# A change to a kernel

A Trainium2 kernel in Tile. Each change is traced through the code before it is run; then its result is given, and at the end why.

## The inputs

From the reference program:

~~~python
D_MODEL = 1024
BATCH = 1
SEQ = 1024
DEPTH = 2
PLE_DIM = 256
MIX_WIDTH = D_MODEL
N_GROUPS_MIX = 4
GROUP_WIDTH = MIX_WIDTH // N_GROUPS_MIX
BLOCK = 128
MLA_HEADS = 4
MLA_Q_RANK = 256
MLA_KV_RANK = 128
MLA_NOPE = 64
MLA_ROPE = 32
MLA_V = GROUP_WIDTH // MLA_HEADS
ROPE_THETA = 10000.0
HY_WIDTH = GROUP_WIDTH
HY_ORDER = 2
HY_EMB = 33
HY_BANDS = (HY_EMB - 1) // 2
HY_FILTER_HIDDEN = 64
HY_FAST_DECAY = 0.3
HY_SLOW_DECAY = 1.5
HY_TARGET = 1e-2
SWA_HEADS = 4
SWA_KV_HEADS = 2
SWA_HEAD_DIM = GROUP_WIDTH // SWA_HEADS
SWA_WINDOW = 128
SSD_D_INNER = GROUP_WIDTH
SSD_HEAD_DIM = 64
SSD_HEADS = SSD_D_INNER // SSD_HEAD_DIM
SSD_GROUPS = 2
SSD_STATE = 128
SSD_CHUNK = BLOCK
D_FF = 2816
SHORT_CONV = 3
LN_EPS = 1e-5
RMS_EPS = 1e-6
NEG_INF = -1e30
ALPHA = (2.0 * DEPTH) ** 0.25
BETA = (8.0 * DEPTH) ** -0.25
IN_WIDTH = sum(IN_SPLITS)
IN_OFFSETS = [int(v) for v in np.cumsum(IN_SPLITS)[:-1]]
kernel_name = "hybrid_parallel_group_encoder"
~~~

The reference program's inputs, by name, type and shape:

~~~text
x: float32 [1, 1024, 1024]
p: float32 [2, 1, 1024, 256]
emb_ln_g: float32 [1024]
emb_ln_b: float32 [1024]
w_in: float32 [2, 1024, 2728]
mla_q_norm: float32 [2, 256]
mla_kv_norm: float32 [2, 128]
mla_w_uq: float32 [2, 256, 384]
mla_w_ukv: float32 [2, 128, 512]
hy_conv_w: float32 [2, 3, 768]
hy_conv_b: float32 [2, 768]
hy_f_w1: float32 [2, 33, 64]
hy_f_b1: float32 [2, 64]
hy_f_freq: float32 [2, 64]
hy_f_w2: float32 [2, 64, 64]
hy_f_b2: float32 [2, 64]
hy_f_w3: float32 [2, 64, 1024]
hy_bias: float32 [2, 2, 256]
swa_sink: float32 [2, 4]
ssd_conv_w: float32 [2, 3, 768]
ssd_conv_b: float32 [2, 768]
ssd_dt_bias: float32 [2, 2, 4]
ssd_a_log: float32 [2, 2, 4]
ssd_d: float32 [2, 2, 4]
mix_norm_g: float32 [2, 1024]
w_out: float32 [2, 1024, 1024]
ln1_g: float32 [2, 1024]
ln1_b: float32 [2, 1024]
ffn_w_gate: float32 [2, 1024, 2816]
ffn_w_up: float32 [2, 1024, 2816]
ffn_conv_w: float32 [2, 3, 2816]
ffn_conv_b: float32 [2, 2816]
ffn_w_down: float32 [2, 2816, 1024]
ln2_g: float32 [2, 1024]
ln2_b: float32 [2, 1024]
ple_w_proj: float32 [2, 256, 1024]
ple_w_gate: float32 [2, 1024, 1024]
ple_b_gate: float32 [2, 1024]
ln3_g: float32 [2, 1024]
ln3_b: float32 [2, 1024]
~~~

## The kernel

This version passes the check below. Parts that the changes do not touch are left out, as marked.

~~~python
import math
from contextlib import ExitStack, contextmanager
import numpy as np
import concourse.bass as bass
import concourse.tile as tile
from concourse import mybir
from concourse._compat import with_exitstack
F32 = mybir.dt.float32
F32R = mybir.dt.float32r
AF = mybir.ActivationFunctionType
ALU = mybir.AluOpType
AX = mybir.AxisListType
PSUM = bass.MemoryType.PSUM
DRAM = bass.MemoryType.DRAM
RIGHT = "right"
# ... lines 16 to 18 left out
LN_EPS, RMS_EPS = 1e-5, 1e-6
# ... lines 20 to 25 left out
T_CQ, T_CKV, T_HY, T_SQ, T_SK, T_SV, T_Z, T_X, T_B, T_C = 0, 2, 3, 9, 11, 12, 13, 15, 17, 19
# ... lines 27 to 29 left out
def interleave(*flows):
    live = [[g, 0, n] for g, n in flows]
    while live:
        f = min(live, key=lambda f: f[1] / f[2])
        try:
            next(f[0])
            f[1] += 1
        except StopIteration:
            live.remove(f)
# ... lines 39 to 53 left out
class Trunk:
    def __init__(self, ctx, tc, t):
        self.ctx, self.tc, self.nc, self.t = ctx, tc, tc.nc, t
    def pool(self, st, name, bufs=1, **kw):
        return st.enter_context(self.tc.tile_pool(name=name, bufs=bufs, **({} if "space" in kw else {"reuse_waits": "tile"}), **kw))
# ... lines 59 to 80 left out
    def mm(self, out, terms):
        n = len(terms)
        for i, (a, b) in enumerate(terms):
            ins = self.nc.tensor.matmul(out, a, b, start=i == 0, stop=i == n - 1)
        return ins.ins
# ... lines 86 to 88 left out
    def one(self, dt=F32):
        return self.ps1.tile([128, 512], dt, name="ps", tag="ps")
# ... lines 91 to 108 left out
    def to_x(self, x, h, tt, pair=False):
# ... lines 110 to 112 left out
        ps = [p2[:, kg * 512:(kg + 1) * 512] if pair else self.one() for kg in range(2)]
        for k in range(8):
            self.nc.tensor.transpose(ps[k // 4][:, k % 4 * 128:k % 4 * 128 + 128], h[:, k * 128:(k + 1) * 128], self.ident)
# ... lines 116 to 131 left out
    def layer_norm(self, h, gb, eps=None, first=None):
        nc = self.nc
        st = first or self.ln_half(h, 0)
# ... lines 135 to 139 left out
        rs = self.sm.tile([128, 1], F32, name="rs")
        nc.gpsimd.tensor_tensor(rs, mv[:, 1:2], self.eps_ln if eps is None else eps, op=ALU.add)
        nc.gpsimd.tensor_tensor(rs, rs, self.mhalf, op=ALU.pow)
        nc.gpsimd.tensor_tensor(nb, nb, rs, op=ALU.mult)
        def scale():
            self.act(h, h, AF.Identity, scale=rs, bias=nb)
# ... lines 146 to 154 left out
        return scale, affine
    def ln_half(self, h, i, st=None):
        if st is None:
            st = self.sm.tile([128, 2, 6], F32, name="st")
        self.nc.vector.bn_stats(st[:, i, :], h[:, i * 512:(i + 1) * 512])
        return st
    def constants(self):
        nc, t = self.nc, self.t
        cp = self.pool(self.ctx, "cst")
        self.ident = cp.tile([128, 128], F32, name="ident")
        nc.sync.dma_start(self.ident, t["c_ident"])
# ... lines 166 to 171 left out
        one = cp.tile([128, 1], F32, name="ones")
        nc.vector.memset(one, 1.0)
        self.ones = one.to_broadcast([128, 128])
# ... lines 175 to 180 left out
        self.zero = cp.tile([128, 1], F32, name="zero")
        nc.vector.memset(self.zero, 0.0)
# ... lines 183 to 213 left out
    def embed(self, mu):
        self.hres = self.dram.tile([T, D], F32, name="hres0")
        x = self.new_x()
        with ExitStack() as st:
# ... lines 218 to 224 left out
            for tt, h in enumerate(hs):
                scale, affine = self.layer_norm(h, gb)
                scale()
# ... lines 228 to 246 left out
    def filters(self, l):
        nc, t, pp = self.nc, self.t, self.pp[l]
        with ExitStack() as st:
# ... lines 250 to 254 left out
            with ExitStack() as s0:
# ... lines 256 to 267 left out
                for i, w in enumerate((w1, w2)):
                    pre = f0.tile([64, T], F32, name="pre")
                    for hf in range(2):
                        ps = self.one()
# ... lines 272 to 288 left out
            for n in range(2):
# ... lines 290 to 294 left out
                for tt in range(8):
# ... lines 296 to 299 left out
                    ps = self.one()
                    pv = ps.rearrange("p (d c) -> p d c", d=2)
                    for d, src in enumerate((s, sr)):
                        self.mm(pv[:, d], [(src[:, cs], w[:, n, d, :]) for w in wv])
# ... lines 304 to 310 left out
                for q, hi, lo in self.bruun(f2, fl(km), fl(kp), 256):
                    fm = self.load_f(f2, "c_fwd", q)
                    kt = f2.tile([128, 2, 256], F32, name="kt")
                    ps = self.one()
                    for j in range(2):
                        self.mm(ps[:, j * 256:(j + 1) * 256], [x for k in range(2) for x in self.p3(
# ... lines 317 to 365 left out
    def conv_fft(self, l, n, pool, z, feature_major, out):
# ... lines 367 to 374 left out
        def spectrum(q, hi, lo):
# ... lines 376 to 378 left out
            zs = self.one()
            for j in range(2):
                self.mm(zs[:, j * 256:(j + 1) * 256], [x for k in range(2) for x in self.p3(
# ... lines 382 to 401 left out
        st = {}
        def inverse(q, ph, pl):
            gm = self.load_f(pool, "c_inv", q)
            os = self.one()
            for j in range(2):
# ... lines 407 to 411 left out
                self.mm(os[:, j * 256:(j + 1) * 256], terms)
# ... lines 413 to 423 left out
            else:
# ... lines 425 to 431 left out
                self.act(B(w, 2, 1), B(d, 1, 1), scale=-1.0 / bt)
                self.act(B(w, 3, 1), B(d, 0, 1), scale=1.0 / bt)
# ... lines 434 to 446 left out
                        self.tt(B(p, 2, 2), B(p, 2, 2), B(qq, 2, 2), ALU.subtract)
                        self.tt(B(ym, 0, 2), B(ym, 0, 2), B(qq, 0, 2), ALU.add, nc.gpsimd)
                        self.tt(B(ym, 2, 2), B(ym, 2, 2), B(qq, 2, 2), ALU.add, nc.gpsimd)
                        self.tt(B(p, 0, 2), B(p, 0, 2), B(qq, 0, 2), ALU.subtract)
                    self.stt(B(ym, 2 * i, 2), B(p, src, 2), c, B(ym, 2 * i, 2), ALU.mult, ALU.add)
        ahead = None
        for q, hi, lo in self.bruun(pool, z, z, 256):
            nxt = spectrum(q, hi, lo)
            if ahead is not None:
                inverse(*ahead)
            ahead = nxt
            yield
        inverse(*ahead)
        out["y"] = st["ym"]
    def in_start(self, l, tile_i):
        if tile_i is None:
            raw = self.wp.tile([128, 8, 64], F32, name="wraw", tag="wraw", bufs=2)
            self.nc.sync.dma_start(raw, self.t["w_krdt"][l])
            w = self.wp.tile([128, 8, 2, 64], F32R, name="wh", tag="whl", bufs=4)
            self.split(w[:, :, 0], w[:, :, 1], raw, self.nc.gpsimd)
        else:
            w = self.load_w(self.t["w_in"][l, tile_i], [128, 8, 128])
        return w, self.two()
    def in_half(self, x, w, ps, hf):
        c0 = hf * 512
        if not isinstance(w, tuple):
            return self.hl_products(ps[:, c0:c0 + 512], [(w[:, k], self.xcol(x[0], k, c0, 512), self.xcol(x[1], k, c0, 512))
                                                         for k in range(8)])
        return self.mm(ps[:, c0:c0 + 512], [t for k in range(8) for t in self.p3(
            w[0][:, k, :], w[1][:, k, :], self.xcol(x[0], k, c0, 512), self.xcol(x[1], k, c0, 512))])
    def in_proj(self, l, x, tile_i):
        w, ps = self.in_start(l, tile_i)
        for hf in range(2):
            self.in_half(x, w, ps, hf)
            if hf == 0:
                yield
        return ps
    def conv3(self, out, ps, cw):
        self.act(out, ps, AF.Identity, scale=cw[:, 1:2], bias=cw[:, 3:4])
        self.stt(out[:, 1:T], ps[:, 0:T - 1], cw[:, 0:1], out[:, 1:T], ALU.mult, ALU.add)
        self.stt(out[:, 0:T - 1], ps[:, 1:T], cw[:, 2:3], out[:, 0:T - 1], ALU.mult, ALU.add)
    def mixers(self, l, x, mu, late, st0):
        nc, t, pp, tc = self.nc, self.t, self.pp[l], self.tc
        dr = lambda n, s: self.dram.tile(s, F32, name=f"{n}{l}")
        yd = [dr(f"y{g}", [128, 2, T]) for g in range(4)]
        x2d, zd = dr("x2", [128, 2, T]), dr("z", [128, 2, T])
        qd, kd, vd, cd = dr("sq", [128, 2, T]), dr("sk", [128, T]), dr("sv", [128, T]), dr("cq", [128, 3, T])
        xbc = [dr(n, [128, 2, T]) for n in ("xs", "bs", "cs")]
        res, sw = {}, ExitStack()
        ss = self.sm.tile([128, 4, 8], F32, name="ss")
        def scalars(su, ps):
            kd40 = self.wp.tile([40, T], F32, name="wraw", tag="wraw", bufs=2)
            self.act(kd40, ps[64:104])
            self.tt(kd40, kd40, ps[0:40], ALU.add)
            pt = self.one()
            ptv = pt[:, 0:320].rearrange("p (a b) -> p a b", b=40)
            for k in range(8):
                nc.tensor.transpose(ptv[:, k, :], kd40[:, k * 128:(k + 1) * 128], self.ident[0:40, 0:40])
            kr = mu.tile([128, 8, 32], F32, name="kr")
            krt = su.tile([128, 8, 32], F32, name="krt")
            v4 = lambda a: a.rearrange("p a (b c) -> p a b c", b=2)
            self.tt(v4(kr), v4(ptv[:, :, 0:32]), self.rope[:, 0], ALU.mult)
            self.tt(v4(krt), v4(ptv[:, :, 0:32])[:, :, ::-1, :], self.rope[:, 1], ALU.mult)
            self.tt(kr, kr, krt, ALU.add)
            res["kr"] = kr
            res["scal"] = self.ssd_scalars(l, su, ptv[:, :, 32:40])
        def plain(pr, ti, dst=None, func=AF.Copy):
            ps = yield from self.in_proj(l, x, ti)
            cv = pr.tile([128, T], F32, name="cv")
            self.act(cv, ps, func)
            if dst is not None:
                nc.sync.dma_start(dst, cv)
            return cv
        def rank_norm(pr, cvs, k0):
            n = len(cvs)
            for hf in range(2):
                cs = slice(hf * 512, (hf + 1) * 512)
                sq = pr.tile([128, 512], F32, name="csq", bufs=1)
                self.act(sq, cvs[0][:, cs], AF.Square)
                if n == 2:
# ... lines 527 to 533 stand in the diff
            for j, cv in enumerate(cvs):
                nc.sync.dma_start(cd[:, k0 + j], cv)
        def proj(pr, su, head, v, x1):
            scalars(su, head[0][1])
            yield
            def conv(ti, c0, ps=None, silu=False):
                if ps is None:
                    ps = yield from self.in_proj(l, x, ti)
                cv = pr.tile([128, T], F32, name="cv")
                self.conv3(cv, ps, pp[:, c0:c0 + 4])
                if silu:
                    self.act(cv, cv, AF.Silu)
                return cv
            def ssd_in(i, ps=None):
                cv = yield from conv(T_X + i, C_SSDC + 4 * i, ps, True)
                nc.sync.dma_start(xbc[i // 2][:, i % 2], cv)
            def turn(cv, i):
                dst = (v, x1)[i // 2]
                for hf in range(2):
                    pt = self.one()
                    for j in range(4):
                        c0 = (hf * 4 + j) * 128
                        nc.tensor.transpose(pt[:, j * 128:(j + 1) * 128], cv[:, c0:c0 + 128], self.ident)
                    self.act(dst[:, hf * 4:hf * 4 + 4, (i % 2) * 128:(i % 2) * 128 + 128],
                             pt.rearrange("p (j c) -> p j c", j=4))
            yield from ssd_in(0, head[1][1])
            yield
            for i in range(6):
                cv = yield from conv(T_HY + i, C_HYC + 4 * i)
                if i >= 4:
                    nc.sync.dma_start(x2d[:, i - 4, :], cv)
                else:
                    turn(cv, i)
                yield
            for i in range(1, 6):
                yield from ssd_in(i)
                yield
            yield from plain(pr, T_SV, vd)
            yield
            yield from plain(pr, T_SK, kd)
            yield
            for i in range(2):
                yield from plain(pr, T_SQ + i, qd[:, i])
                yield
            ckv = yield from plain(pr, T_CKV)
            yield
            rank_norm(pr, [ckv], 2)
            cq = [(yield from plain(pr, T_CQ))]
            yield
            cq.append((yield from plain(pr, T_CQ + 1)))
            yield
            rank_norm(pr, cq, 0)
            for i in range(2):
                yield from plain(pr, T_Z + i, zd[:, i], AF.Silu)
                yield
        def hyena(st, v, x1):
            yield from self.filters(l)
            hy = self.pool(st, f"hy{l}", 2)
            flat = lambda a: a.rearrange("p a c -> p (a c)")
            o = {}
            yield from self.conv_fft(l, 0, hy, flat(v), False, o)
            for i in range(4):
                cs = slice(i * 512, (i + 1) * 512)
                self.tt(flat(v)[:, cs], o["y"][:, cs], flat(x1)[:, cs], ALU.mult, nc.gpsimd if i % 2 else nc.vector)
            x2 = hu.tile([128, 2, T], F32, name="x2", tag="x1")
            nc.sync.dma_start(x2, x2d)
            for _ in range(3):
                yield
            yield from self.conv_fft(l, 1, hy, flat(v), True, o)
            for hf in range(2):
                cs = slice(hf * 512, (hf + 1) * 512)
                self.tt(x2[:, :, cs], x2[:, :, cs], o["y"][:, :, cs], ALU.mult, nc.gpsimd if hf else nc.vector)
                nc.sync.dma_start(yd[1][:, :, cs], x2[:, :, cs])
                yield
        su = None
        with ExitStack() as ssu:
            with ExitStack() as st:
                head = [self.in_start(l, i) for i in (None, T_X)]
                for hf in range(2):
                    for h in head:
                        ins = self.in_half(x, *h, hf)
                    if hf == 0 and late:
                        late(ins)
                su = self.pool(ssu, f"su{l}", side=RIGHT)
                hu = self.pool(st, f"hu{l}")
# ... lines 619 to 625 stand in the diff
            with ExitStack() as st:
                mc = self.pool(st, f"mc{l}", 2)
                interleave((self.ssd(l, st, res["scal"], xbc, zd, yd[3]), 44), (self.swa(l, w2, yd[2], qd, kd, vd), 32),
                           (self.mla_keys(l, mc, m1, att, cd, res["kr"]), 50))
            sw.close()
        rows, ahead = {}, {}
        def out_ahead():
            for _ in range(28):
                yield
            rows[1] = self.out_weights(l, 1, self.wp)
            for hf in range(2):
                ahead[hf] = y = self.wp.tile([128, 2, 512], F32, name="wraw", tag="wraw", bufs=2)
                nc.sync.dma_start(y, yd[1][:, :, hf * 512:(hf + 1) * 512])
                yield
                sq = m2.tile([128, 2, 512], F32, name="sq", bufs=1)
                sums = self.squares(ss, 1, hf, [y[:, j] for j in range(2)], [sq[:, j] for j in range(2)])
                yield
                sums()
        with ExitStack() as sa:
# ... lines 645 to 663 stand in the diff
            nc.tensor.matmul(pb[:, j * 128:(j + 1) * 128], m[:, j:j + 1].to_broadcast([128, 128]), self.ident, start=True, stop=True)
        return pb
    def squares(self, ss, g, hf, y, sq):
# ... lines 667 to 673 stand in the diff
        bc = lambda c: pp[:, c:c + 8].unsqueeze(1).to_broadcast([128, 8, 8])
        xx, e, z, z2, dt, A = (new(n) for n in ("s_x", "s_e", "s_z", "s_z2", "s_dt", "s_A"))
        self.tt(xx, dtr, bc(C_DTB), ALU.add)
        self.act(e, xx, AF.Abs)
        self.act(e, e, AF.Exp, scale=-1.0)
        nc.vector.tensor_scalar(z, e, 2.0, None, op0=ALU.add)
        nc.vector.reciprocal(z, z)
        self.tt(z, z, e, ALU.mult)
        self.tt(z2, z, z, ALU.mult)
        nc.vector.tensor_scalar(dt, z2, 2.0 / 17, 2.0 / 15, op0=ALU.mult, op1=ALU.add)
        for k in (13, 11, 9, 7, 5, 3, 1):
            self.tt(dt, dt, z2, ALU.mult)
            nc.vector.tensor_scalar(dt, dt, 2.0 / k, None, op0=ALU.add)
        self.tt(dt, dt, z, ALU.mult)
        self.stt(dt, xx, 0.0, dt, ALU.max, ALU.add)
        ea = mu.tile([128, 8], F32, name="s_ea")
        self.act(ea, pp[:, C_ALOG:C_ALOG + 8], AF.Exp)
        self.stt(A, dt, -1.0, ea.unsqueeze(1).to_broadcast([128, 8, 8]), ALU.mult, ALU.mult)
        acs, w, dec = new("s_acs"), new("s_w"), new("s_dec")
        ps = self.one()
        pv = ps[:, 0:128].rearrange("p (i c j) -> p i c j", i=2, c=8)
        for d in range(2):
            nc.tensor.matmul(pv[:, 0, :, d * 4:d * 4 + 4], self.tri[:, d, :], A[:, :, d * 4:d * 4 + 4], start=True, stop=True)
        nc.tensor.matmul(pv[:, 1], self.ones, A, start=True, stop=True)
        self.act(acs, pv[:, 0])
        self.tt(w, pv[:, 1], acs, ALU.subtract)
        self.act(w, w, AF.Exp)
        self.tt(w, w, dt, ALU.mult)
        self.act(dec, pv[:, 1], AF.Exp)
        dsum = mu.tile([128, 2], F32, name="dsum")
        self.tt(dsum, pp[:, C_D:C_D + 2], pp[:, C_D + 2:C_D + 4], ALU.add)
        eacs = new("s_eacs")
        self.act(eacs, acs, AF.Exp)
        nc.vector.tensor_scalar(acs, acs, -1.0, None, op0=ALU.mult)
        return dt, A, acs, w, dec, dsum, eacs
    def ssd(self, l, ss, scal, xbc, zd, yd):
        nc = self.nc
        dt, A, nacs, w, dec, dsum, eacs = scal
        res = {}
        for j in range(3):
            pair = self.xp.tile([128, 2, T], F32, name="xbc", tag="X")
            for g in range(2):
                nc.sync.dma_start(pair[:, g], xbc[j][:, g])
                res[j, g] = pair[:, g]
        s2 = self.pool(ss, f"sq{l}", 2)
        prev, xt = [], []
        for g in range(2):
            prev.append(self.xp.tile([128, 8, 2, 128], F32, name="prev", tag="X"))
            xt.append(self.xp.tile([128, 2, 8, 128], F32R, name="xt", tag="X"))
        for g in range(2):
            nc.gpsimd.memset(prev[g][:, 0, 0, :], 0.0)
            nc.gpsimd.memset(prev[g][:, 7, 1, :], 0.0)
        def jv(a, c, g, n):
            return a[:, c, :].rearrange("p (d h) -> p d h", d=2)[:, :, 2 * g:2 * g + 2].unsqueeze(3).to_broadcast([128, 2, 2, n])
        def states(c, g):
            cs = slice(c * 128, (c + 1) * 128)
            xT, BT = res[0, g], res[1, g]
            pt = self.one()
            nc.tensor.transpose(pt[:, 0:128], xT[:, cs], self.ident)
            nc.tensor.transpose(pt[:, 128:256], BT[:, cs], self.ident)
            yield
            bt = [s2.tile([128, 128], F32R, name=f"bt{i}", bufs=3) for i in range(2)]
            self.act(xt[g][:, 0, c], pt[:, 0:128])
            self.act(bt[0], pt[:, 128:256])
            self.tt(xt[g][:, 1, c], pt[:, 0:128], r(xt[g][:, 0, c]), ALU.subtract)
            self.tt(bt[1], pt[:, 128:256], r(bt[0]), ALU.subtract)
            xd = s2.tile([128, 2, 2, 64], F32, name="xd")
            xv = pt[:, 0:128].rearrange("p (h d) -> p h d", h=2).unsqueeze(1)
            self.tt(xd, xv.to_broadcast([128, 2, 2, 64]), jv(w, c, g, 64), ALU.mult)
            yield
            xh = [s2.tile([128, 256], F32R, name=f"xd{i}") for i in range(2)]
            self.split(*xh, xd.rearrange("p d h c -> p (d h c)"), nc.gpsimd)
            yield
            ps = self.one()
            self.mm(ps[:, 0:256], self.p3(bt[0], bt[1], xh[0], xh[1]))
            yield
            if c:
                self.act(prev[g][:, c - 1, 1, :], ps[:, 128:256])
            for h in range(2):
                hs = slice(h * 64, h * 64 + 64)
# ... lines 754 to 765 left out
        def output(c, g):
# ... lines 767 to 771 left out
            bc = self.one()
# ... lines 773 to 785 left out
            ph = [s2.tile([128, 256], F32R, name=f"pr{i}") for i in range(2)]
# ... lines 787 to 790 left out
            pc = self.one()
            self.mm(pc[:, 0:128], self.p3(bh[0], bh[1], ch[0], ch[1]))
            self.mm(pc[:, 256:512], self.p3(ch[0], ch[1], ph[0], ph[1]))
# ... lines 794 to 804 left out
            py = self.one()
            nc.tensor.transpose(py[:, 256:384], yo[:, 0].rearrange("p h x -> p (h x)"), self.ident)
# ... lines 807 to 809 left out
            self.mm(py[:, 0:256], self.p3(xt[g][:, 0, c], xt[g][:, 1, c], wh[0], wh[1]))
# ... lines 811 to 827 left out
        for hf in range(2):
# ... lines 829 to 841 left out
    def mla_keys(self, l, mc, m1, att, cd, kr):
# ... lines 843 to 853 left out
        def key(tt):
            cs = slice(tt * 128, (tt + 1) * 128)
            ps = self.one()
            self.mm(ps, self.p3(ck[0][:, cs], ck[1][:, cs], wkv[0], wkv[1]))
# ... lines 858 to 864 left out
            pt = self.one()
            for h in range(4):
                nc.tensor.transpose(pt[0:96, h * 128:(h + 1) * 128], ks[:, h, :], self.ident)
# ... lines 868 to 878 left out
    def mla(self, l, m2, att, yd):
# ... lines 880 to 887 left out
        def query(tt):
            cs = slice(tt * 128, (tt + 1) * 128)
            ps = self.one()
            self.mm(ps[:, 0:384], [z for k in range(2) for z in self.p3(cn[0][:, k, cs], cn[1][:, k, cs], wq[0][:, k, :], wq[1][:, k, :])])
# ... lines 892 to 901 left out
            pt = self.one()
            for h in range(4):
                nc.tensor.transpose(pt[0:96, h * 128:(h + 1) * 128], qs[:, h, :], self.ident)
# ... lines 905 to 909 left out
        def scores(u):
# ... lines 911 to 914 left out
            for kh in range(2):
                ks_ = slice(kh * 512, (kh + 1) * 512)
                self.mm(s[:, ks_], self.p3(qt[0][:, hs], qt[1][:, hs], kT[0][h // 2][0:96, h % 2, ks_], kT[1][h // 2][0:96, h % 2, ks_]))
# ... lines 918 to 922 left out
            self.act(P, s, AF.Exp, scale=sc, bias=mx, accum_out=sm)
# ... lines 924 to 927 left out
        def probs(u, P):
# ... lines 929 to 933 left out
            for kh in range(2):
                pt = self.one()
                for j in range(4):
                    c0 = (kh * 4 + j) * 128
                    nc.tensor.transpose(pt[:, j * 128:(j + 1) * 128], P[:, c0:c0 + 128], self.ident)
                self.split(hi[:, kh * 4:kh * 4 + 4, o], lo[:, kh * 4:kh * 4 + 4, o], pt.rearrange("p (j q) -> p j q", j=4))
        def values(u):
            qp, h, _ = u
            hi, lo = PT.pop((qp, h))
            po = self.one()
# ... lines 944 to 963 left out
    def swa(self, l, w2, yd, qd, kd, vd):
# ... lines 965 to 969 left out
        for hf in range(2):
            pt = self.one()
            for j in range(4):
                c0 = (hf * 4 + j) * 128
                nc.tensor.transpose(pt[:, j * 128:(j + 1) * 128], raw[:, c0:c0 + 128], self.ident)
            hl = [V[:, hf * 4:hf * 4 + 4, :, i].rearrange("p j g d -> p (j g) d") for i in range(2)]
            self.split(*hl, pt.rearrange("p (j d) -> p j d", j=8))
        for kv in range(2):
# ... lines 978 to 989 left out
            for j in range(2):
                a, b = half[j], half[1 - j]
                self.act(Q[j][a], raw[a], scale=0.125)
                self.stt(Q[j][b], raw[a], 0.125, r(Q[j][a]), ALU.mult, ALU.subtract)
            yield
            def block(n):
# ... lines 996 to 1004 left out
                for h in range(2):
                    ps.append(p2[:, h * 512:(h + 1) * 512])
                    self.mm(ps[h][:, 0:nk * 128], [(Q[h][:, qs], KH[:, k0 * 128:k1 * 128]), (Q[h][:, qs], KL[:, k0 * 128:k1 * 128])])
                yield
                for h in range(2):
                    s = w2.tile([128, 384], F32, name="ws", tag=f"ws{h}", bufs=3)[:, 0:nk * 128]
                    nc.vector.tensor_tensor_reduce(out=s, in0=ps[h][:, 0:nk * 128], in1=ab[:, h, o0:o0 + nk * 128], scale=1.0,
                                                   scalar=pp[:, c0 + h:c0 + h + 1], op0=ALU.add, op1=ALU.max,
                                                   accum_out=mx[:, h:h + 1])
# ... lines 1014 to 1017 left out
                for h in range(2):
                    self.act(S[h], S[h], AF.Exp, bias=mx[:, h:h + 1], accum_out=sm[:, h:h + 1])
# ... lines 1020 to 1024 left out
                for h in range(2):
                    nc.gpsimd.tensor_tensor(dg[:, h], self.ident, sm[:, h:h + 1].to_broadcast([128, 128]), op=ALU.mult)
# ... lines 1027 to 1036 left out
                po = self.one()
# ... lines 1038 to 1046 left out
    def out_weights(self, l, g, pool):
        out = []
        for k in (2 * g, 2 * g + 1):
# ... lines 1050 to 1054 left out
            self.act(hl[0], raw, scale=gain)
# ... lines 1056 to 1058 left out
    def out_proj(self, l, st, yd, ss, w, ahead):
        nc, t = self.nc, self.t
        hp = self.pool(st, f"hp{l}", 8, side=RIGHT)
        with ExitStack() as so:
# ... lines 1063 to 1066 left out
            rs = self.sm.tile([128, 4, 8], F32, name="rsg")
            def features(yn, g, hf, y=None):
# ... lines 1069 to 1074 left out
                if not summed:
                    sq = sp.tile([128, 2, 512], F32, name="sq", bufs=4)
                    return self.squares(ss, g, hf, [y[:, j] for j in range(2)], [sq[:, j] for j in range(2)])
            def scales(g):
                nc.vector.tensor_scalar(rs[:, g, :], ss[:, g, :], ALPHA ** 2 / 256, ALPHA ** 2 * RMS_EPS, op0=ALU.mult, op1=ALU.add)
                nc.gpsimd.tensor_tensor(rs[:, g, :], rs[:, g, :], self.mhalf.to_broadcast([128, 8]), op=ALU.pow)
            def product(tt, g, yn):
                ts = slice((tt % 4) * 128, (tt % 4) * 128 + 128)
                for oh in range(2):
                    os_ = slice(oh * 512, (oh + 1) * 512)
                    ps = self.one()
                    ins = self.mm(ps, [z for j in range(2) for z in self.p3(
                        yn[0][tt // 4][:, 2 * (g // 2) + j, ts], yn[1][tt // 4][:, 2 * (g // 2) + j, ts],
                        w[g][j][0][:, os_], w[g][j][1][:, os_])])
                    if g or oh == 0:
                        self.stt(H[tt][:, os_], ps, rs[:, g, tt:tt + 1], H[tt][:, os_], ALU.mult, ALU.add)
                    else:
                        tmp = sp.tile([128, 512], F32, name="tmp")
                        self.act(tmp, ps, scale=rs[:, g, tt:tt + 1])
# ... lines 1094 to 1147 left out
    def blocks(self, todo, j):
        sl = slice(j * 128, (j + 1) * 128)
        for h, ps, _ in todo:
            for k in range(4):
                self.nc.tensor.transpose(ps[:, k * 128:(k + 1) * 128], h[:, k * 128:(k + 1) * 128], self.ident)
# ... lines 1153 to 1214 left out
    def gate_up(self, l, H, hp, x, fd):
        nc, t, pp = self.nc, self.t, self.pp[l]
        add, sub = ALU.add, ALU.subtract
        with ExitStack() as st:
# ... lines 1219 to 1231 left out
            def product(w, b):
                ps = self.one()
                wh, wl = [w[:, i].rearrange("p (k m) -> p k m", k=4) for i in range(2)]
                self.mm(ps, [z for k in range(4) for z in self.p3(wh[:, k], wl[:, k], b[0][:, k], b[1][:, k])])
# ... lines 1236 to 1289 left out
            for j in range(4):
# ... lines 1291 to 1301 left out
                self.blocks([(h0[:, b], self.one(), B["t4"])], j)
# ... lines 1303 to 1306 left out
    def down(self, l, fd, H, end, ed):
        nc, t, pp = self.nc, self.t, self.pp[l]
        with ExitStack() as st:
# ... lines 1310 to 1312 left out
            def products(ch, ff, dn):
# ... lines 1314 to 1320 left out
                for t2 in range(0, 8, 2):
                    todo = [(self.one(), tt, oh) for tt in (t2, t2 + 1) for oh in range(2)]
# ... lines 1323 to 1350 left out
    def ple_proj(self, l, pool, big, ed):
        nc, t = self.nc, self.t
        wq = [self.load_w(t["ple_w_proj"][l, k * 128:(k + 1) * 128, :], [128, D]) for k in range(2)]
        def prepare(tt):
            pr = pool.tile([128, 256], F32, name="pr")
            nc.sync.dma_start(pr, t["p"][l, tt * 128:(tt + 1) * 128, :])
            pt = self.one()
            for k in range(2):
                nc.tensor.transpose(pt[:, k * 128:(k + 1) * 128], pr[:, k * 128:(k + 1) * 128], self.ident)
# ... lines 1360 to 1363 left out
        for tt in range(8):
# ... lines 1365 to 1368 left out
            for oh in range(2):
                os_ = slice(oh * 512, (oh + 1) * 512)
                pq = self.one()
                self.mm(pq, [z for k in range(2) for z in self.p3(
# ... lines 1373 to 1376 left out
    def ple(self, l, x, H, ed, late, end):
        nc, t = self.nc, self.t
        xh, xl = x
        with ExitStack() as st:
# ... lines 1381 to 1385 left out
            for oh in range(2):
# ... lines 1387 to 1392 left out
                with self.in_order(*[E.DVE, E.Activation, E.Pool][:3 * oh]):
                    for tt in range(8):
                        e = p2.tile([128, 512], F32, name="e2")
                        nc.sync.dma_start(e, ed[:, tt, os_])
                        pg = self.one()
                        if oh == 0 and tt in (1, 3):
                            late(tt // 2)
                        ins = self.mm(pg, [z for k in range(8) for z in self.p3(
# ... lines 1401 to 1413 left out
def _constants():
    f = np.float32
    c = {"c_ident": np.eye(128, dtype=f)}
    u = np.triu(np.ones((128, 128), f))
# ... lines 1418 to 1514 left out
~~~

## The check

Each version is built for the chip and then run in the instruction-level simulator with its race detector on. The run must end, and the outputs must be finite and agree with the reference within bounds. A version can fail by a data race, a semaphore race, a deadlock, NaN or inf, wrong values, a read of memory that it has not written, or a refusal by the build. The simulator fills memory that was never written with NaN and refuses most reads of bytes that still belong to an earlier tile. Tile gives a tile its slot at its first write; tiles of one tag take their slots in the order in which the code first writes them, while other ready work may be reordered; a deadlock over slots is found when the kernel is built.

## Change 1, to the kernel above

~~~diff
--- before.py
+++ after.py
@@ -527,7 +527,7 @@
                     s1 = self.one()
                     self.act(s1, cvs[1][:, cs], AF.Square)
                     self.tt(sq, sq, s1, ALU.add)
-                rs = self.inv_rms([sq], 128 * n)
+                rs = self.inv_rms(sq, 128 * n)
                 for j, cv in enumerate(cvs):
                     k = C_GQ + k0 + j
                     self.stt(cv[:, cs], cv[:, cs], pp[:, k:k + 1], rs, ALU.mult, ALU.mult)
@@ -619,7 +619,7 @@
                 pr = self.pool(st, f"pr{l}", 2)
                 v = hu.tile([128, 8, 256], F32, name="v")
                 x1 = hu.tile([128, 8, 256], F32, name="x1")
-                interleave((hyena(st, v, x1), 1), (proj(pr, su, head, v, x1), 42))
+                interleave((hyena(st, v, x1), 27 + 8 + 3 + 8 + 2), (proj(pr, su, head, v, x1), 42))
             m1 = self.pool(st0, f"m1_{l}")
             w2 = self.pool(sw, f"w2_{l}", 2, side=RIGHT)
             att = {}
@@ -645,19 +645,15 @@
             m2 = self.pool(sa, f"m2_{l}", 2)
             interleave((self.mla(l, m2, att, yd[0]), 40), (out_ahead(), 36))
         return yd, ss, rows, ahead
-    def token_sums(self, out, sq):
-        nc = self.nc
-        ps = self.one()
-        self.mm(ps, [(self.ones, s) for s in sq])
+    def token_sums(self, sq):
+        ps = self.one()[:, 0:4]
         for j in range(4):
-            d = ps[:, j * 128:(j + 1) * 128]
-            nc.vector.tensor_tensor_reduce(out=d, in0=d, in1=self.ident, scale=1.0, scalar=self.zero, op0=ALU.mult,
-                                           op1=ALU.add, accum_out=out[:, j:j + 1])
+            self.nc.tensor.matmul(ps[:, j:j + 1], sq[:, j * 128:(j + 1) * 128], self.ones[:, 0:1], start=True, stop=True)
+        return ps
     def inv_rms(self, sq, n):
         nc = self.nc
         m = self.sm.tile([128, 4], F32, name="ms")
-        self.token_sums(m, sq)
-        nc.vector.tensor_scalar(m, m, 1.0 / n, RMS_EPS, op0=ALU.mult, op1=ALU.add)
+        nc.vector.tensor_scalar(m, self.token_sums(sq), 1.0 / n, RMS_EPS, op0=ALU.mult, op1=ALU.add)
         nc.gpsimd.tensor_tensor(m, m, self.mhalf.to_broadcast([128, 4]), op=ALU.pow)
         pb = self.one()
         for j in range(4):
@@ -667,7 +663,7 @@
         for j in range(2):
             self.act(sq[j], y[j], AF.Square)
         self.tt(sq[0], sq[0], sq[1], ALU.add, self.nc.gpsimd)
-        return lambda: self.token_sums(ss[:, g, hf * 4:hf * 4 + 4], [sq[0]])
+        return lambda: self.nc.vector.tensor_copy(ss[:, g, hf * 4:hf * 4 + 4], self.token_sums(sq[0]))
     def ssd_scalars(self, l, mu, dtr):
         nc, pp = self.nc, self.pp[l]
         new = lambda n: mu.tile([128, 8, 8], F32, name=n)
~~~

### Trace

1. The hunks, in order.
 - `rank_norm`: passes `sq` (tile `csq`, [128,512] F32) where it passed `[sq]`.
 - `mixers`: hyena's weight in `interleave` goes from 1 to 27+8+3+8+2 = 48. This moves its instructions in program order against those of `proj`, so it touches `v`, `x1`, `x2d` and the PSUM tag `ps`.
 - `token_sums`: signature becomes `(sq)`. Four matmuls go into columns 0 to 3 of one `ps` bank, the four diagonal reductions go, and the PSUM view is returned.
 - `inv_rms`: `tensor_scalar` reads that view and writes `m`.
 - `squares`: the closure copies the view into `ss[:, g, hf*4:hf*4+4]`.

2. Signatures. `inv_rms(sq, 128 * n)` calls `self.token_sums(sq)`, and `sq[:, j * 128:(j + 1) * 128]` slices a [128,512] tile. In `squares` the argument is a Python list of APs, built as `[sq[:, j] for j in range(2)]`, so `sq[0]` is a [128,512] AP and slices the same way. Had a list reached `token_sums`, `sq[:, ...]` would fail. Both printed call sites pass a tile or an AP. The closure evaluates `sq[0]` late, but `sq` is local to that call of `squares`, so it cannot be rebound.

3. Matmul arithmetic. Is the orientation right? The Trainium skill's TensorE page gives `lhsT.T @ rhs`. Here lhsT is `sq[:, j*128:(j+1)*128]`, K = 128 features and M = 128 tokens; rhs is `self.ones[:, 0:1]`, K = 128 and N = 1. The output is [128,1], with partition p holding the sum over features of token j*128+p. The old code formed `ones.T @ s`, whose column t on every partition is token t's sum, then took the diagonal against `ident`, so `out[p, j]` was token j*128+p. The results are the same. For j=0 tokens 0..127 go to column 0; for j=3 tokens 384..511 go to column 3.

4. Operand legality. Both operands are F32: `csq` is declared F32, the `sq` in `out_ahead` and the one in `features` are F32, and `one` is F32. `self.ones` is `one.to_broadcast([128, 128])`, so its first column is the real [128,1] column, filled by `nc.vector.memset(one, 1.0)` in `constants`. The output is fp32 in PSUM within one bank. M = 128 covers all partitions, so the view's four columns are fully written before the read.

5. Does `start=True` four times in one bank destroy earlier columns? The skill's PSUM page says that `first_mm` clears the written bits over the 2 KiB bank and quadrants, but not the data. Column 0 is complete after its single matmul, and nothing accumulates onto it later. Clearing its bit when j=1 starts therefore changes no value. VectorE reads the bytes, not the bits. Closed by each column having exactly one matmul with start and stop.

6. Readers of the view. `nc.vector.tensor_scalar(m, self.token_sums(sq), 1.0 / n, RMS_EPS, ...)` takes one PSUM input of [128,4] and writes SBUF `m` of [128,4]. `tensor_copy` writes four fp32 columns of `ss`. VectorE may read PSUM, and only one tensor input comes from there. The next reader of `m` is GpSimd's `pow`, which reads SBUF only. Columns 4 to 511 of the bank are unwritten in this tile, but the view `[:, 0:4]` keeps every reader off them. The removed reductions also wrote `d` in PSUM in place; nothing else read that. `self.zero` loses a reader, which takes away no write that another instruction needs.

7. PSUM slots in `rank_norm` with n=2: `s1` is written and then read by `self.tt(sq, sq, s1, ...)`; next come the sums bank and `pb`. Each earlier one has its last reader before the next is needed, so even a small `ps` ring releases in order. `rs` = `pb` is last read by the `stt` loop over `cvs` before the next `hf`.

8. Interleave by hand. Old keys: hyena runs once and reaches 1/1; proj then runs 42 trips to 42/42; hyena, first in the list, wins the tie and goes to 2, after which proj ends. So hyena followed nearly all of proj. New keys: hyena 1/48, proj 1/42, hyena 2/48 against 1/42 = 0.0238: hyena at 0.0208 goes first, and so on, with about 7 proj trips per 8 hyena trips.
 Counting proj's yields: 1 (scalars) + 1 + 6×2 + 5×2 + 2 + 2 + 4 + 2 + 2 + 2 + 4 = 42, agreeing with the weight.

9. Does hyena read `v` before `turn` has written it in program order? This is the dangerous part, since Tile only tracks accesses in the order the code emits them. `turn(cv, i)` for i=0,1 fills the two 128-column halves of `v`, all eight j through `hf*4:hf*4+4`; i=2,3 fill `x1`. After two head trips, `in_proj` yields once and the loop once, so `turn` for i=1 runs in proj's sixth trip and for i=3 in its tenth. The x2d stores for i=4 and 5 are emitted by the fourteenth.
 Hyena reads `flat(v)` first in `conv_fft`, after the yields of `filters`. Those yields are in left-out lines; the weight's first term, 27, names them. The terms 3 and 2 match the printed `range(3)` and `range(2)` yields, and 8 fits one yield per `bruun` output of width 256. At hyena trip 28 its key was 27/48 = 0.5625, so proj has made about 24 trips. 24 exceeds 6, 10 and 14. Even a count of 10 for `filters` would leave about 9 proj trips before `v` is read.

10. The later accesses. The product with `x1` comes eight hyena trips after that, so `x1` has long been filled. `x2` shares tag `x1` with the default single buffer in `hu`; its first write is the DMA from `x2d`, emitted after the four reads of `flat(x1)`. Proj does not touch `x1` after its tenth trip, so the slot can be released. Hyena's own write of `v` follows all of `turn`'s writes, and proj never reads or writes `v` again.

11. Can interleaving make a slot cycle? `in_proj` holds its weights and a `two()` tile over one yield, during which hyena emits one trip or occasionally two. Printed hyena allocations are `one()` tiles, `kt` in `f2` and tiles in `hy`. `zs` in `spectrum` is made in a plain function, so no yield falls inside it. Proj's `turn` tiles are each read before the next yield. `scalars` and the matmul work read `x`, which now lives beside hyena's work; printed hyena lines take nothing from `xp`. How `filters` holds its banks across yields lies in left-out lines, and the ring sizes too, so this part cannot be decided entirely.

12. Pool nesting. `pr` is opened before `interleave`, and hyena's first trip already came before proj's first in the old order. Proj opens no pool. `filters` closes its own stack before `hy` opens, and `pr` stays open until `st` exits in both versions. The pools' nesting and peak are therefore unaltered.

13. Weighing. The sums are the same mathematically, with legal operands and no unwritten column read. The riskiest new access is hyena's read of `flat(v)` while proj is still running; `turn(cv, i)` at proj's sixth trip, against about 24 by then, closes it. A remaining doubt is a slot cycle through unseen lines of `filters`. The forecast is that the version passes.

Verdict before the run: it passes the check (chance of passing: 84 in 100).

### Result

The version passed the check.

## Why change 1 passed

A near version produced NaN or inf:

~~~text
NonfiniteError: x20_403 has 262144 nan elements, 100%
~~~

From that version to this one:

~~~diff
--- before.py
+++ after.py
@@ -528,5 +528,5 @@
                     self.act(s1, cvs[1][:, cs], AF.Square)
                     self.tt(sq, sq, s1, ALU.add)
-                rs = self.inv_rms([sq], 128 * n)
+                rs = self.inv_rms(sq, 128 * n)
                 for j, cv in enumerate(cvs):
                     k = C_GQ + k0 + j
@@ -620,5 +620,5 @@
                 v = hu.tile([128, 8, 256], F32, name="v")
                 x1 = hu.tile([128, 8, 256], F32, name="x1")
-                interleave((hyena(st, v, x1), 1000), (proj(pr, su, head, v, x1), 42))
+                interleave((hyena(st, v, x1), 27 + 8 + 3 + 8 + 2), (proj(pr, su, head, v, x1), 42))
             m1 = self.pool(st0, f"m1_{l}")
             w2 = self.pool(sw, f"w2_{l}", 2, side=RIGHT)
@@ -646,17 +646,13 @@
             interleave((self.mla(l, m2, att, yd[0]), 40), (out_ahead(), 36))
         return yd, ss, rows, ahead
-    def token_sums(self, out, sq):
-        nc = self.nc
-        ps = self.one()
-        self.mm(ps, [(self.ones, s) for s in sq])
+    def token_sums(self, sq):
+        ps = self.one()[:, 0:4]
         for j in range(4):
-            d = ps[:, j * 128:(j + 1) * 128]
-            nc.vector.tensor_tensor_reduce(out=d, in0=d, in1=self.ident, scale=1.0, scalar=self.zero, op0=ALU.mult,
-                                           op1=ALU.add, accum_out=out[:, j:j + 1])
+            self.nc.tensor.matmul(ps[:, j:j + 1], sq[:, j * 128:(j + 1) * 128], self.ones[:, 0:1], start=True, stop=True)
+        return ps
     def inv_rms(self, sq, n):
         nc = self.nc
         m = self.sm.tile([128, 4], F32, name="ms")
-        self.token_sums(m, sq)
-        nc.vector.tensor_scalar(m, m, 1.0 / n, RMS_EPS, op0=ALU.mult, op1=ALU.add)
+        nc.vector.tensor_scalar(m, self.token_sums(sq), 1.0 / n, RMS_EPS, op0=ALU.mult, op1=ALU.add)
         nc.gpsimd.tensor_tensor(m, m, self.mhalf.to_broadcast([128, 4]), op=ALU.pow)
         pb = self.one()
@@ -668,5 +664,5 @@
             self.act(sq[j], y[j], AF.Square)
         self.tt(sq[0], sq[0], sq[1], ALU.add, self.nc.gpsimd)
-        return lambda: self.token_sums(ss[:, g, hf * 4:hf * 4 + 4], [sq[0]])
+        return lambda: self.nc.vector.tensor_copy(ss[:, g, hf * 4:hf * 4 + 4], self.token_sums(sq[0]))
     def ssd_scalars(self, l, mu, dtr):
         nc, pp = self.nc, self.pp[l]
~~~

The easiest place to break is the order in which `interleave` emits the two flows. A read emitted before its write has no write to wait for; that rule follows from the dependency tracking and from the message. With weight 48, hyena's first read of `flat(v)` comes with its key at 27/48 (taking the printed 27 as the yields of `filters`), when proj has made 24 trips. Its load `nc.sync.dma_start(x2, x2d)` comes at 35/48, after 31. Proj fills `v` by trip 6, `x1` by trip 10 and `x2d` by trip 14.

The near version's weight of 1000 reverses this. Hyena reaches 24/1000 before proj's second trip and 48/1000 before its third, so by the same count the `x2d` load is emitted after two proj trips. Its writes, for `i >= 4`, come in trips 12 and 14. The message fits: `x20` is `dr("x2", ...)` for layer 0, and 128·2·1024 = 262144, all NaN. `v` was also read too early there, though the message names only `x20`.

The sums hold separately: each of four columns is one start-and-stop matmul, and `[:, 0:4]` confines the reader.

On a chip. No chip run of this version is shown, and a pass in the simulator leaves that open.

The trace in hindsight. The forecast was right. Steps 8 and 9 decided it: the 7-to-8 pace, proj's 42 yields, and 24 proj trips against the needed 6, 10 and 14 all recount correctly. Step 11 has two slips that change nothing in the forecast: `scalars` reads the PSUM tile `head[0][1]`, not `x`, and the list of hyena's printed allocations omits `pre` in `f0` and `x2` in `hu`. Steps 9 and 11 rested on left-out lines: the 27 yields of `filters` were taken from the printed sum, and the bank ring sizes were left open. The pass settles step 11's doubt: no slot cycle and no space refusal arose. Step 9's fallback of 10 yields also holds, with 9 proj trips before `v` is read; for the `x2d` load the same count gives 18/48 and 16 trips, above 14.

To carry over. When the weights of interleaved emitters change, count the producer's trips at each consumer read, DRAM tiles included, and require that the writes were emitted earlier.
